# A change to a kernel

A Trainium2 kernel in raw Bass for eight cores. Each change is traced through the code before it is run; then its result is given, and at the end why.

## The inputs

From the reference program:

~~~python
D_MODEL = 1024
BATCH = 8
SEQ = 8192
DEPTH = 1
DEC_BATCH = 32
DEC_SEQ = 32
C_CONV = D_MODEL // 2
CONV_K = 31
C_SGU = D_MODEL // 2
SGU_GROUPS = 4
SGU_GROUP_DIM = C_SGU // SGU_GROUPS
SGU_CHUNK = 128
D_FF = int(math.ceil((8 * D_MODEL / 3) / 256) * 256)
N_IN = 2 * C_CONV + 2 * C_SGU + 2 * D_MODEL
EPS = 1e-6
def setup_inputs(seed: int = 0) -> dict:
    key = jax.random.key(seed)
    ks = jax.random.split(key, 24)
    f32 = jnp.float32
    nrm = lambda k, s, sc: jax.random.normal(k, s, f32) * sc
    return {
        "x_prompt": nrm(ks[0], (BATCH, SEQ, D_MODEL), 1.0),
        "x_sample": nrm(ks[1], (DEC_BATCH, DEC_SEQ, D_MODEL), 1.0),
        "cache_conv": nrm(ks[2], (DEPTH, DEC_BATCH, CONV_K - 1, C_CONV), 0.5),
        "g_mix": 1.0 + nrm(ks[3], (DEPTH, D_MODEL), 0.02),
        "w_in": nrm(ks[4], (DEPTH, D_MODEL, N_IN), D_MODEL ** -0.5),
        "b_in": nrm(ks[5], (DEPTH, N_IN), 0.02),
        "w_dw": nrm(ks[6], (DEPTH, CONV_K, C_CONV), CONV_K ** -0.5),
        "b_dw": nrm(ks[7], (DEPTH, C_CONV), 0.02),
        "ln_a_g": 1.0 + nrm(ks[8], (DEPTH, C_CONV), 0.02),
        "ln_a_b": nrm(ks[9], (DEPTH, C_CONV), 0.02),
        "w_a_out": nrm(ks[10], (DEPTH, C_CONV, D_MODEL), C_CONV ** -0.5),
        "b_a_out": nrm(ks[11], (DEPTH, D_MODEL), 0.02),
        "ln_v_g": 1.0 + nrm(ks[12], (DEPTH, C_SGU), 0.02),
        "ln_v_b": nrm(ks[13], (DEPTH, C_SGU), 0.02),
        "w_s": nrm(ks[14], (DEPTH, SGU_GROUPS, SGU_CHUNK, SGU_CHUNK), SGU_CHUNK ** -0.5),
        "b_s": 1.0 + nrm(ks[15], (DEPTH, SGU_GROUPS, SGU_CHUNK), 0.1),
        "w_b_out": nrm(ks[16], (DEPTH, C_SGU, D_MODEL), C_SGU ** -0.5),
        "w_o": nrm(ks[17], (DEPTH, D_MODEL, D_MODEL), 0.5 * D_MODEL ** -0.5),
        "g_ffn": 1.0 + nrm(ks[18], (DEPTH, D_MODEL), 0.02),
        "w_ffn_in": nrm(ks[19], (DEPTH, D_MODEL, 2 * D_FF), D_MODEL ** -0.5),
        "w_ffn_out": nrm(ks[20], (DEPTH, D_FF, D_MODEL), 0.5 * D_FF ** -0.5),
        "g_final": 1.0 + nrm(ks[21], (D_MODEL,), 0.02),
    }
~~~

## The kernel

This version passes the check below. Parts that the changes do not touch are left out, as marked.

~~~python
import numpy as np
from contextlib import ExitStack
import concourse.bass as bass
import concourse.mybir as mybir
from concourse.bass_utils import run_bass_kernel_spmd
F32 = mybir.dt.float32
BF16 = mybir.dt.bfloat16
AF = mybir.ActivationFunctionType
ALU = mybir.AluOpType
D = 1024
SEQ = 8192
NCORE = 8
CC = 512
CS = 512
KW = 31
DFF = 2816
NJ = DFF // 128
EPS = 1e-6
TP = 512
# ... lines 20 to 23 left out
        st.append(dict(name=name, src="w_in", nk=8, k0=0, cols=[(c0, 512)]))
    st.append(dict(name="b_out", src="w_b_out", nk=4, k0=0, cols=[(0, 1024)]))
    st.append(dict(name="a_out", src="w_a_out", nk=4, k0=0, cols=[(0, 1024)]))
    for h in range(2):
        st.append(dict(name=f"wo{h}", src="w_o", nk=8, k0=0, cols=[(h * 512, 512)]))
# ... lines 29 to 31 left out
    st.append(dict(name="fi5", src="w_ffn_in", nk=8, k0=0, cols=[(2560, 256), (DFF + 2560, 256)]))
# ... lines 33 to 57 left out
def build_program(n_prompt=SEQ // TP):
# ... lines 59 to 61 left out
    S = n_prompt
    ITERS = [[0, S]] + [[n] for n in range(1, n_prompt)]
    NIT = len(ITERS)
    SEQUENCE = [m for it in ITERS for m in it]
    SLOTS = {m: [0, 1, 2, 3] for m in range(n_prompt)}
    SLOTS[S] = [4]
# ... lines 68 to 87 left out
    def tiles(t):
        return [(m, i) for m in ITERS[t] for i in range(nt(m))]
# ... lines 90 to 95 left out
    cch = din("cch", [120, CC])
    g_mix = din("g_mix", [D])
    w_in = din("w_in", [D, 4096])
    b_in = din("b_in", [4096])
# ... lines 100 to 105 left out
    ln_v_g = din("ln_v_g", [CS])
    ln_v_b = din("ln_v_b", [CS])
    w_s = din("w_s", [4, 128, 128])
    b_s = din("b_s", [4, 128])
    w_b_out = din("w_b_out", [CS, D])
    w_o = din("w_o", [D, D])
    g_ffn = din("g_ffn", [D])
    w_ffn_in = din("w_ffn_in", [D, 2 * DFF])
    w_ffn_out = din("w_ffn_out", [DFF, D])
    g_final = din("g_final", [D])
# ... lines 116 to 125 left out
    def sb(name, shape, dt):
        return es.enter_context(nc.sbuf_tensor(name, list(shape), dt))
    def sem(name):
        return es.enter_context(nc.semaphore(name))
    with es:
# ... lines 131 to 135 left out
        RR = sb("RR", [128, NJ, 640], BF16)
        gl = sb("gl", [128, 4, 544], BF16)
        gls = sb("gls", [128, 4, 248], BF16)
        acc = sb("acc", [128, 4, 640], F32)
        glf = sb("glf", [128, 4, 128], F32)
        usb = sb("usb", [128, 4, 640], BF16)
        vhat = sb("vhat", [128, 2, CS], F32)
        vnf = sb("vnf", [128, CS], F32)
        vg = sb("vg", [128, 5, CS], BF16)
        ycsb = sb("ycsb", [128, 4, 640], BF16)
        yctm = sb("yctm", [128, 5, CC], BF16)
        sa = ycsb
        ybin = sb("ybin", [128, 4, 640], BF16)
        t1 = sb("t1", [128, 2, TP], BF16)
        stf = sb("stf", [128, CC], F32)
        hst = glf[:].rearrange("p a b -> p (a b)")
# ... lines 152 to 155 left out
        wsT = sb("wsT", [128, 4, 128], BF16)
        wsTb = sb("wsTb", [128, 4, 128], BF16)
        cst = sb("cst", [128, 4, 128], F32)
        csts = sb("csts", [128, 4, 128], F32)
        gvb = sb("gvb", [128, CS], F32)
        bvb = sb("bvb", [128, CS], F32)
        bsb = sb("bsb", [128, 4, 128], F32)
        gfb = sb("gfb", [128, D], F32)
        gnb = [sb("gmb", [128, D], F32), sb("gffb", [128, D], F32)]
# ... lines 165 to 167 left out
        bzb = sb("bzb", [128, CS], F32)
# ... lines 169 to 176 left out
        lnb = sb("lnb", [128, 2, 5], F32)
        ps = es.enter_context(nc.psum_tensor("ps", [128, 8, 512], F32))
        wsn = vhat[:, 0, :].rearrange("p (g s) -> p g s", s=128)
        wsTf = vhat[:, 1, :].rearrange("p (g s) -> p g s", s=128)
# ... lines 181 to 188 stand in the diff
                if d < n:
                    return home[:, d * 128:(d + 1) * 128]
                d -= n
        PSUM_STAGES = ("cst", "wdw", "wsm", "rowsum", "wss", "hist", "state", "xT", "gate", "lin",
                       "u", "v", "yt", "ga", "sgu", "sa", "gb", "ao", "bo", "wo", "hT2", "fg", "fu",
                       "fo0", "fo1", "conv")
        pe_ = {k: sem("pe_" + k) for k in PSUM_STAGES}
        ev_ = {k: sem("ev_" + k) for k in PSUM_STAGES}
        foq_ = [sem("pe_foq0"), sem("pe_foq1")]
        d_cst = sem("d_cst")
        d_late = sem("d_late")
        d_wss = sem("d_wss")
# ... lines 201 to 205 left out
        d_gm = sem("d_g_mix")
        d_xT = sem("d_xT")
        d_x0 = [sem("d_x0_%d" % i) for i in range(5)]
        d_wdw = sem("d_wdw")
        l_dgd = sem("l_diag_dve")
        l_dga = sem("l_diag_act")
# ... lines 212 to 217 stand in the diff
        c_idb = sem("c_idb")
        s_vb = sem("v_bias")
        l_mask = sem("l_mask")
        l_wsT = sem("l_wsT")
        l_cst = sem("l_cst")
        l_csts = sem("l_csts")
        l_zero2 = sem("l_zero2")
        l_mask2 = sem("l_mask2")
# ... lines 226 to 242 left out
        s_sg = sem("sgu_sum")
        s_mg = sem("merge_done")
        def early_hT2(t):
            return tiles(t)[:-4]
# ... lines 247 to 258 stand in the diff
            T2 = tiles(t)
            more = t + 1 < NIT
# ... lines 261 to 266 stand in the diff
            if t == 0:
                order += [("xT", m, i) for m, i in tiles(1)]
            order += [("yt", m, i) for m, i in T2]
            order += [("gb", m, i) for i in range(4, 8) for m in M]
            order += [("sa", m, i) for m in M for i in range(4)]
            order += [("bo", m, c) for c in range(8) for m in M]
            order += [("ao", m, c) for c in range(8) for m in M]
            if more:
                order += [("gate", m, i) for i in range(4) for m in ITERS[t + 1]]
            order += [("wo", m, 2 * i + h) for m, i in T2 for h in range(2)]
            if more:
                order += [("hT2", *x) for x in early_hT2(t)]
                order += [("lin", m, i) for i in range(4) for m in ITERS[t + 1]]
                order += [("hT2", *x) for x in T2 if x not in early_hT2(t)]
                order += [("v", m, i) for m, i in tiles(t + 1)]
                order += [("state", m, 0) for m in ITERS[t + 1] if m in STATES]
            else:
                order += [("hT2", *x) for x in T2]
            order += [(kind, m, j) for _, groups in FFN_STAGES for kind, j, _ in groups for m in M]
            order += [("fo0", m, i) for m, i in T2]
            if t == 0 and NIT > 2:
                order += [("xT", m, i) for m, i in tiles(2)]
            order += [("fo1", m, i) for m, i in T2]
        PLACE = {key: g for g, key in enumerate(order)}
        assert len(PLACE) == len(order)
        CNT = {}
        _seen = {}
        for key in order:
# ... lines 295 to 298 left out
        def bank(stage, m, i):
            return PLACE[stage, m, i] % 8
# ... lines 301 to 321 left out
        LOADS = [(-1, "a_gate"), (-1, "a_lin"), (-1, "v")]
# ... lines 323 to 332 left out
        def cast(g):
            return LOADS[g][0] <= keep_pass(LOADS[g][1])
# ... lines 335 to 337 left out
        CAST_LAST = max(g for g in range(len(LOADS)) if cast(g))
# ... lines 339 to 384 left out
        def x_groups(t):
            T2 = tiles(t)
            return [[x] for x in T2] if t == 0 else [T2]
# ... lines 388 to 395 left out
        def tensor_program(pe):
            taken = [0]
            def weights(t, name):
                g = LOAD_NO[t, name]
                pe.wait_ge(landing(g), ring_landed(g))
                return slot_view(g)
            def take_bank(stage, m, i):
                assert order[taken[0]] == (stage, m, i), (order[taken[0]], stage, m, i)
# ... lines 404 to 407 left out
                return bank(stage, m, i)
# ... lines 409 to 416 left out
            def project(stage, m, i, W, w0):
                b = take_bank(stage, m, i)
                h = hT[IT_OF[m] % 2]
                for kc in range(8):
                    ins = pe.matmul(psf(b, width(m)), lhsT=W[:, kc, w0:w0 + 128],
                                    rhs=h[:, kc, cols(m)], start=(kc == 0), stop=(kc == 7))
                ins.then_inc(pe_[stage], 1)
            def gate_groups(t, W):
                if t < 3:
                    pe.wait_ge(ev_["xT"], cnt("xT", *tiles(t)[-1]))
                else:
                    pe.wait_ge(d_xT, xT_landed(t))
                for i in range(4):
                    for m in ITERS[t]:
                        project("gate", m, i, W, i * 128)
            def lin_group(t, i, W):
                for m in ITERS[t]:
                    project("lin", m, i, W, i * 128)
            def history():
                pe.wait_ge(d_late, 16 * 3)
                b = take_bank("hist", 0, 0)
                for cc in range(4):
                    ins = pe.transpose(out=ps[:, b, cc * 120:(cc + 1) * 120],
                                       in_=hst[0:120, cc * 128:(cc + 1) * 128],
                                       identity=ident_f[0:120, 0:120])
                ins.then_inc(pe_["hist"], 1)
            def state_groups(t):
                for m in ITERS[t]:
                    if m in STATES:
                        pe.wait_ge(s_glf, 4 * (STATES.index(m) + 1))
                        b = take_bank("state", m, 0)
                        for cc in range(4):
                            ins = pe.transpose(out=ps[:, b, cc * 128:(cc + 1) * 128],
                                               in_=glf[:, cc, :], identity=ident_f[:])
                        ins.then_inc(pe_["state"], 1)
            def conv_diag(m):
                for cc in range(4):
                    pe.wait_ge(ev_["lin"], cnt("lin", m, cc))
                    b = take_bank("conv", m, cc)
                    T = width(m)
                    for k in range(KW):
                        if m == S:
                            rhs = gls[:, cc, 0:248].rearrange("p (s r) -> p s r", r=62)[:, :, k:k + 32]
                            out = psf(b, 128).rearrange("p (s r) -> p s r", r=32)
                        else:
                            rhs = gl[:, cc, k:k + T]
                            out = psf(b, T)
                        ins = pe.matmul(out, lhsT=diag(cc, k), rhs=rhs, start=(k == 0),
                                        stop=(k == KW - 1))
                    ins.then_inc(pe_["conv"], 1)
            def conv_rows(t):
                if t == 0:
                    pe.wait_ge(ev_["conv"], cnt("conv", ITERS[0][-1], 3))
# ... lines 470 to 477 left out
            def v_groups(t):
                W = weights(t - 1, "v")
                h = hT[t % 2]
                for m, i in tiles(t):
# ... lines 482 to 484 left out
                    if t == 0:
                        pe.matmul(psf(b), lhsT=ident_f[:], rhs=bzb[:], start=True, stop=False,
                                  skip_group_check=True)
                    for kc in range(8):
                        ins = pe.matmul(psf(b), lhsT=h[:, kc, tcol(m, i)], rhs=W[:, kc, :],
                                        start=False, stop=(kc == 7), skip_group_check=True)
                    ins.then_inc(pe_["v"], 1)
            def gb_groups(t, hh):
                W = weights(t, "gb%d" % hh)
                for i in range(4):
                    for m in ITERS[t]:
                        project("gb", m, hh * 4 + i, W, i * 128)
            pe.wait_ge(d_cst, 16 * len(VEC_ROWS))
            pe.wait_ge(c_idf, 1)
            b = take_bank("cst", 0, 0)
            pe.transpose(out=psf(b, 128), in_=vrows[:], identity=ident_f[:]).then_inc(pe_["cst"], 1)
            pe.wait_ge(d_wdw, 16)
            b = take_bank("wdw", 0, 0)
            for cc in range(4):
                ins = pe.transpose(out=ps[:, b, cc * 128:(cc + 1) * 128],
                                   in_=wdwr[:, cc * 128:(cc + 1) * 128], identity=ident_f[:])
            ins.then_inc(pe_["wdw"], 1)
# ... lines 507 to 535 stand in the diff
                ins = pe.transpose(out=ps[:, b, g * 128:(g + 1) * 128], in_=wsn[:, g, :],
                                   identity=ident_f[:])
            ins.then_inc(pe_["wss"], 1)
            for t in range(NIT):
                M = ITERS[t]
                h_now = hT[t % 2]
                if t == 0:
                    v_groups(0)
                W = weights(t, "u")
# ... lines 545 to 550 stand in the diff
                        for m in M:
                            project("ga", m, hh * 4 + i, W, i * 128)
                pe.wait_ge(ev_["wss"], 1)
                pe.wait_ge(l_wsT, 1)
                for m, i in tiles(t):
                    wsx = wsTb if m == S else wsT
                    pe.wait_ge(s_vg, tcnt(m, i))
                    b = take_bank("sgu", m, i)
                    for g in range(4):
                        ins = pe.matmul(ps[:, b, g * 128:(g + 1) * 128],
                                        lhsT=vg[:, SLOTS[m][i], g * 128:(g + 1) * 128],
# ... lines 562 to 571 left out
                for m in M:
                    for cc in range(4):
                        b = take_bank("sa", m, cc)
                        for i in range(nt(m)):
                            ins = pe.transpose(out=psb(b)[:, i * 128:(i + 1) * 128],
                                               in_=yctm[:, SLOTS[m][i], cc * 128:(cc + 1) * 128],
                                               identity=ident_b[:])
                        ins.then_inc(pe_["sa"], 1)
                Wb = weights(t, "b_out")
                pe.wait_ge(ev_["sgu"], cnt("sgu", *tiles(t)[-1]))
                for c in range(8):
                    for m in M:
                        b = take_bank("bo", m, c)
                        for kc in range(4):
                            ins = pe.matmul(psf(b, width(m)), lhsT=Wb[:, kc, c * 128:(c + 1) * 128],
                                            rhs=ybin[:, kc, cols(m)], start=(kc == 0), stop=(kc == 3))
                        ins.then_inc(pe_["bo"], 1)
                Wa = weights(t, "a_out")
                pe.wait_ge(ev_["sa"], cnt("sa", M[-1], 3))
# ... lines 591 to 598 left out
                    gate_groups(t + 1, weights(t, "a_gate"))
                W0 = weights(t, "wo0")
                W1 = weights(t, "wo1")
                pe.wait_ge(s_mg, 8 * (ORD[M[-1]] + 1))
                for m, i in tiles(t):
                    for h in range(2):
                        b = take_bank("wo", m, 2 * i + h)
                        W = W0 if h == 0 else W1
# ... lines 607 to 611 left out
                if t + 1 < NIT:
                    for m, k in early_hT2(t):
                        to_hT("hT2", m, k)
                    W = weights(t, "a_lin")
# ... lines 616 to 625 left out
                for name, groups in FFN_STAGES:
                    W = weights(t, name)
# ... lines 628 to 630 left out
                for h in range(2):
# ... lines 632 to 637 left out
                    for q in range(3):
                        W = weights(t, "fo%d%d" % (h, q))
                        nk = 8 if q < 2 else 6
                        pe.wait_ge(ev_["fu"], cnt("fu", M[-1], 8 * q + nk - 1))
# ... lines 642 to 652 left out
        def scalar_program(act):
            squares = []
            def square(which, m, i):
                k = SLOTS[m][i]
                if which == 0:
                    t = IT_OF[m]
                    if t == 0:
                        act.wait_ge(d_x0[k], 16)
                    else:
                        act.wait_ge(d_xst, 16 * t)
                    src = x_tile(m, i)
                else:
                    st, c = ("wo", cnt("wo", m, 2 * i + 1)) if which == 1 else ("fo1", cnt("fo1", m, i))
                    act.wait_ge(ev_[st], c)
                    src = xa[:, k, :]
                if len(squares) >= 2:
                    act.wait_ge(sq_[squares[-2][0]], squares[-2][1])
                act.activation(out=junk[:, len(squares) % 2, :], in_=src, func=AF.Square,
                               accum_out=ss[:, which, k:k + 1]).then_inc(sq_[which], 1)
                squares.append((which, tcnt(m, i)))
            def root(which, group):
                (m, i), (m1, i1) = group[0], group[-1]
                a, b = SLOTS[m][i], SLOTS[m1][i1] + 1
                act.wait_ge(sq_[which], tcnt(m1, i1))
                act.activation(out=sd[:, which, a:b], in_=ss[:, which, a:b], func=AF.Sqrt,
                               scale=1.0 / D, bias=epst[:]).then_inc(sd_[which], 1)
            def from_hT(stage, m, i):
                act.wait_ge(pe_[stage], cnt(stage, m, i))
                act.activation(out=hT[IT_OF[m] % 2][:, :, tcol(m, i)],
                               in_=psb(bank(stage, m, i)).rearrange("p (k t) -> p k t", t=128),
                               func=AF.Copy).then_inc(ev_[stage], 1)
# ... lines 684 to 714 left out
            def gate_sigmoids(t):
                for i in range(4):
                    for m in ITERS[t]:
                        gated("gate", m, i, RR[:, 16 + i, cols(m)], AF.Sigmoid, col("b_in", 4 + i))
            def history():
                act.wait_ge(pe_["hist"], 1)
                b = bank("hist", 0, 0)
                for cc in range(4):
                    ins = act.activation(
                        out=gls[:, cc, 0:248].rearrange("p (s r) -> p s r", r=62)[:, :, 0:30],
                        in_=ps[:, b, cc * 120:(cc + 1) * 120].rearrange("p (s r) -> p s r", r=30),
                        func=AF.Copy)
                ins.then_inc(ev_["hist"], 1)
            def state_rows(t):
                for m in ITERS[t]:
                    if m in STATES:
                        act.wait_ge(pe_["state"], cnt("state", m, 0))
                        if STATES.index(m) == 1:
                            act.wait_ge(d_state, 16 * (4 if STATES[0] == S else 1))
                        act.activation(out=stf[:], in_=psf(bank("state", m, 0)),
                                       func=AF.Copy).then_inc(ev_["state"], 1)
            def gb_sigmoids(t, hh):
                for i in range(4):
                    for m in ITERS[t]:
                        c = hh * 4 + i
                        gated("gb", m, c, RR[:, 8 + c, cols(m)], AF.Sigmoid, col("b_in", 24 + c))
            def conv_bias(m):
                for cc in range(4):
                    gated("conv", m, cc, ycsb[:, cc, cols(m)], AF.Identity, col("b_dw", cc))
            def v_bias(t):
                for m, i in tiles(t):
                    prev = bank_free("v", m, i)
                    act.wait_ge(prev[0], prev[1])
                    act.activation(out=psf(bank("v", m, i)), in_=bzb[:], func=AF.Copy).then_inc(s_vb, 1)
            def x_transposes(t):
                for m, i in tiles(t):
# ... lines 751 to 784 stand in the diff
            for d in range(2, 4 * KW, 3):
# ... lines 786 to 797 stand in the diff
                "p (g t) -> p g t", t=128), func=AF.Copy).then_inc(ev_["wss"], 1)
            for t in range(NIT):
                M = ITERS[t]
                T2 = tiles(t)
                if t > 0:
                    for m, i in tiles(t - 1):
                        square(2, m, i)
                    root(2, tiles(t - 1))
                if t == 0:
                    v_rows(0)
                for m in M:
# ... lines 809 to 814 stand in the diff
                for hh in range(2):
                    for i in range(4):
                        for m in M:
                            c = hh * 4 + i
                            gated("ga", m, c, RR[:, c, cols(m)], AF.Sigmoid, col("b_in", 16 + c))
# ... lines 820 to 829 left out
                for m in M:
                    for cc in range(4):
                        act.wait_ge(pe_["sa"], cnt("sa", m, cc))
                        act.activation(out=sa[:, cc, cols(m)],
                                       in_=psb(bank("sa", m, cc))[:, 0:width(m)],
                                       func=AF.Silu, scale=col("ln_a_g", cc),
                                       bias=col("ln_a_b", cc)).then_inc(ev_["sa"], 1)
                if t + 1 < NIT:
                    gate_sigmoids(t + 1)
                for m, i in T2:
                    square(1, m, i)
                    root(1, [(m, i)])
# ... lines 842 to 847 left out
                if t + 1 < NIT:
                    v_rows(t + 1)
                    state_rows(t + 1)
# ... lines 851 to 857 left out
                if t + 2 < NIT:
                    root(0, tiles(t + 2))
                    act.wait_ge(pe_["fu"], cnt("fu", M[-1], NJ - 1))
# ... lines 861 to 868 left out
        def vector_program(dve):
            tap = {t: 0 for t in range(1, NIT)}
            def conv_to(t, upto):
                while t in tap and tap[t] < upto:
# ... lines 873 to 887 left out
                    if k == KW - 1:
                        dve.wait_ge(pe_["ao"], cnt("ao", ITERS[t - 1][-1], 7))
# ... lines 890 to 892 left out
            def normal(which, m, i):
                k = SLOTS[m][i]
# ... lines 895 to 902 left out
                dve.scalar_tensor_tensor(out=htm[:, g % 4, :], in0=src, scalar=rs_[:, which, k:k + 1],
                                         in1=gnb[which][:], op0=ALU.mult,
                                         op1=ALU.mult).then_inc(s_htm[which], 1)
            def inverse(which, group, n):
                (m, i), (m1, i1) = group[0], group[-1]
                a, b = SLOTS[m][i], SLOTS[m1][i1] + 1
# ... lines 909 to 912 left out
                inverse(0, g, XROOT[g[0]])
                for m, i in g:
                    normal(0, m, i)
            def y_normal(t, steps):
# ... lines 917 to 924 stand in the diff
                    if steps:
                        conv_to(t + 1, min(TAPS, tap[t + 1] + steps))
            def stats(which, stage, m, i, src):
                k = SLOTS[m][i]
# ... lines 929 to 932 left out
            def ln_finish(which, m, i):
                k, n = SLOTS[m][i], tcnt(m, i)
# ... lines 935 to 941 left out
            def glu(t):
                for m in ITERS[t]:
                    if 0 < m < S:
                        dve.tensor_copy(out=gl[:, :, 0:30], in_=gl[:, :, TP:TP + 30]).then_inc(
                            s_halo, 1)
                        dve.wait_ge(s_halo, m)
                for i in range(4):
                    for m in ITERS[t]:
                        T = width(m)
                        dve.wait_ge(pe_["lin"], cnt("lin", m, i))
                        dve.wait_ge(ev_["gate"], cnt("gate", m, i))
                        b = bank("lin", m, i)
                        sig = RR[:, 16 + i, cols(m)]
                        if m in STATES:
                            k = STATES.index(m)
                            if k == 1:
                                dve.wait_ge(pe_["state"], 1)
                            dve.scalar_tensor_tensor(
                                out=glf[:, i, :], in0=ps[:, b, T - 128:T], scalar=col("b_in", i),
                                in1=RR[:, 16 + i, c0(m) + T - 128:c0(m) + T], op0=ALU.add,
                                op1=ALU.mult).then_inc(s_glf, 1)
                            dve.wait_ge(s_glf, 4 * k + i + 1)
                        if m == S:
                            dst = gls[:, i, 0:248].rearrange("p (s r) -> p s r", r=62)[:, :, 30:62]
                            v4 = lambda a: a.rearrange("p (s r) -> p s r", r=32)
                        else:
                            dst = gl[:, i, 30:30 + T]
                            v4 = lambda a: a
                        dve.scalar_tensor_tensor(out=dst, in0=v4(psf(b, T)), scalar=col("b_in", i),
                                                 in1=v4(sig), op0=ALU.add,
                                                 op1=ALU.mult).then_inc(ev_["lin"], 1)
            def gated_v(m, i, t):
                k = SLOTS[m][i]
# ... lines 975 to 978 left out
                if m == S:
                    dve.tensor_tensor(out=vnf[:], in0=vh, in1=gvb[:], op=ALU.mult).then_inc(s_vnf, 1)
                    dve.wait_ge(s_vnf, 1)
                    dve.tensor_copy(out=vg[:, k, :], in_=vnf[:]).then_inc(s_vg, 1)
                    dve.wait_ge(s_vg, tcnt(m, i))
                    dve.tensor_tensor(out=vnf[:], in0=vnf[:], in1=bvb[:], op=ALU.add).then_inc(s_vn2, 1)
                else:
                    dve.tensor_tensor(out=vg[:, k, :], in0=vh, in1=gvb[:], op=ALU.mult).then_inc(s_vg, 1)
            def v_rows(t):
                T2 = tiles(t)
                for m, i in T2:
                    stats(0, "v", m, i, psf(bank("v", m, i)))
# ... lines 991 to 995 left out
            dve.memset(vrows[:], 0.0).then_inc(c_mem, 1)
            dve.memset(ones_f[:], 1.0).then_inc(c_mem, 1)
            dve.memset(wdwr[:], 0.0).then_inc(c_mem, 1)
            dve.memset(epst[:], EPS).then_inc(c_mem, 1)
            dve.memset(gl[:, :, 0:30], 0.0).then_inc(c_mem, 1)
            dve.wait_ge(c_idf, 1)
            dve.tensor_copy(out=ident_b[:], in_=ident_f[:]).then_inc(c_idb, 1)
            dve.wait_ge(c_mem, 5)
# ... lines 1004 to 1009 stand in the diff
                    cc, k = d // KW, d % KW
                    dve.tensor_scalar(out=diag(cc, k), in0=ident_f[:], scalar1=wcol[:, cc, k:k + 1],
# ... lines 1012 to 1023 stand in the diff
                    out=cst[:, g, :], in0=ps[:, b, g * 128:(g + 1) * 128],
                    scalar=col("ln_v_b", g), in1=bsb[:, g, :], op0=ALU.mult, op1=ALU.add)
                if g < 3:
                    ins.then_inc(l_cst, 1)
            ins.then_inc(ev_["rowsum"], 1)
            dve.wait_ge(l_cst, 3)
            dve.wait_ge(ev_["rowsum"], 1)
            for q in range(4):
                dve.tensor_copy(out=csts[:, :, 32 * q:32 * q + 32],
                                in_=cst[:, :, 0:32]).then_inc(l_csts, 1)
            for t in range(NIT):
                M = ITERS[t]
                T2 = tiles(t)
                h_now = hT[t % 2]
                if t == 0:
                    v_rows(0)
                if t == 0:
# ... lines 1041 to 1044 left out
                for m, i in T2:
                    cstx = csts if m == S else cst
                    dve.wait_ge(pe_["sgu"], cnt("sgu", m, i))
                    dve.wait_ge(l_csts, 4)
                    b = bank("sgu", m, i)
# ... lines 1050 to 1054 left out
                    if t > 0:
                        dve.wait_ge(pe_["bo"], cnt("bo", ITERS[t - 1][-1], 7))
                    dve.tensor_tensor(out=ybin[:, :, tcol(m, i)],
                                      in0=psf(b).rearrange("p (g t) -> p g t", t=128),
                                      in1=usb[:, :, tcol(m, i)], op=ALU.mult).then_inc(ev_["sgu"], 1)
                for a, (m, i) in enumerate(T2):
                    stats(1, "yt", m, i, psb(bank("yt", m, i))[:, 0:512])
# ... lines 1062 to 1064 left out
                for c in range(8):
                    for m in M:
                        dve.wait_ge(pe_["bo"], cnt("bo", m, c))
                        dve.wait_ge(ev_["gb"], cnt("gb", m, c))
                        dve.tensor_tensor(out=h_now[:, c, cols(m)],
                                          in0=psf(bank("bo", m, c), width(m)),
                                          in1=RR[:, 8 + c, cols(m)], op=ALU.mult).then_inc(
                                              ev_["bo"], 1)
                for c in range(8):
                    for m in M:
# ... lines 1075 to 1078 left out
                        dve.wait_ge(ev_["ga"], cnt("ga", m, c))
                        dve.scalar_tensor_tensor(out=t1[:, tb, 0:T], in0=psf(bank("ao", m, c), T),
                                                 scalar=col("b_a_out", c), in1=RR[:, c, cols(m)],
                                                 op0=ALU.add, op1=ALU.mult).then_inc(ev_["ao"], 1)
                        dve.wait_ge(ev_["ao"], n)
# ... lines 1084 to 1089 stand in the diff
                        dve.wait_ge(d_xa, 16 * t)
                    for h in range(2):
                        dve.wait_ge(pe_["wo"], cnt("wo", m, 2 * i + h))
                        dve.tensor_tensor(out=xa[:, k, h * 512:(h + 1) * 512],
                                          in0=psf(bank("wo", m, 2 * i + h)),
# ... lines 1095 to 1098 left out
                if t + 1 < NIT:
                    glu(t + 1)
                    v_rows(t + 1)
                for name, groups in FFN_STAGES:
                    if name[:2] == "fu":
                        conv_to(t + 1, 14 * int(name[2]) + 6)
                    for kind, j, _ in groups:
                        if kind == "fu":
                            for m in M:
# ... lines 1108 to 1110 left out
                                dve.tensor_tensor(out=RR[:, j, cols(m)],
                                                  in0=psf(bank("fu", m, j), width(m)),
                                                  in1=RR[:, j, cols(m)], op=ALU.mult).then_inc(
# ... lines 1114 to 1117 left out
                for h in range(2):
                    conv_to(t + 1, 90 if h == 0 else 108)
                    for m, i in T2:
                        k = SLOTS[m][i]
                        st = "fo%d" % h
                        dve.wait_ge(pe_[st], cnt(st, m, i))
                        dve.tensor_tensor(out=xa[:, k, h * 512:(h + 1) * 512],
                                          in0=psf(bank(st, m, i)),
# ... lines 1126 to 1128 left out
        def gpsimd_program(pool):
# ... lines 1130 to 1132 left out
            def load_xa(t):
                if t == 0:
                    for m, i in tiles(0):
                        src = xs[:, :] if m == S else xp[i * 128:(i + 1) * 128, :]
                        pool.dma_start(out=xa[:, SLOTS[m][i], :], in_=src).then_inc(
                            d_x0[SLOTS[m][i]], 16)
                    return
                pool.wait_ge(d_yout, 16 * tcnt(*tiles(t - 1)[-1]))
                pool.dma_start(out=xa[:, 0:4, :], in_=rows_of(xs, xp, ITERS[t][0])).then_inc(d_xa, 16)
            def load_xst(t):
                if t > 1:
                    pool.wait_ge(s_htm[0], tcnt(*tiles(t - 1)[-1]))
                pool.dma_start(out=xst[:], in_=rows_of(xs, xp, ITERS[t][0])).then_inc(d_xst, 16)
            def cast_in(g):
                if g >= 4:
                    s_, v_ = slot_read(g - 4)
                    pool.wait_ge(s_, v_)
                    if kept(g - 4):
                        pool.wait_ge(d_wout[g % 4], kept_done(g - 4))
                s = stage_of(g)
                for k0, k1, w0, wn, at in cast_parts(g):
                    r0 = (s["k0"] + k0) * 128
                    src = dram_in[s["src"]][r0:r0 + (k1 - k0) * 128, w0:w0 + wn]
                    pool.dma_start(out=slot_view(g)[:, k0:k1, at:at + wn],
                                   in_=src.rearrange("(k p) n -> p k n", p=128)).then_inc(
                                       d_cast[g % 4], 16)
            def store_state(t):
                for m in ITERS[t]:
                    if m not in STATES:
                        continue
                    pool.wait_ge(ev_["state"], STATES.index(m) + 1)
                    if m == S:
# ... lines 1165 to 1169 left out
            load_xa(0)
            pool.wait_ge(c_mem, 2)
            pool.affine_select(out=ident_f[:], in_=ones_f[:], pattern=[[-1, 128]],
                               compare_op=ALU.is_equal, fill=0.0, base=0,
# ... lines 1174 to 1190 stand in the diff
                if cast(g):
                    cast_in(g)
            for t in range(NIT):
                if 0 < t < NIT - 2:
# ... lines 1195 to 1200 stand in the diff
                for m, i in tiles(t):
                    pool.wait_ge(s_yfin, tcnt(m, i))
                    dst = ys[:, :] if m == S else yp[m * TP + i * 128:m * TP + (i + 1) * 128, :]
                    pool.dma_start(out=dst, in_=xa[:, SLOTS[m][i], :]).then_inc(d_yout, 16)
# ... lines 1205 to 1209 left out
        def sync_program(sp):
            sp.wait_ge(c_mem, 1)
            for name, (r0, n) in VEC_ROWS.items():
                src = dram_in[name].rearrange("(n p) -> n p", p=128)
                sp.dma_start(out=vrows[r0:r0 + n, :], in_=src).then_inc(d_cst, 16)
            def ring_in(g):
# ... lines 1216 to 1218 left out
                sp.wait_ge(s_, v_)
                if kept(g - 4):
                    sp.wait_ge(d_wout[g % 4], kept_done(g - 4))
                f = KEEP_OF[s["name"]]
                if LOADS[g][0] == LOADS[f][0] + 1:
                    sp.wait_ge(d_wout[f % 4], kept_done(f))
                sp.dma_start(out=ring[:, g % 4, 0:w], in_=wscr[s["idx"], :, 0:w]).then_inc(
                    d_ring[g % 4], 16)
            def keep(g):
                s = stage_of(g)
                w = s["nk"] * s["ncol"]
# ... lines 1230 to 1243 stand in the diff
                    keep(held)
                    held = None
                if kept(g):
                    held = g
            for k in range(4):
                sp.wait_ge(d_wout[k], kept_done(max(g for g in range(CAST_LAST + 1)
                                                    if g % 4 == k and kept(g))))
            sp.wait_ge(d_yout, 16 * tcnt(*tiles(NIT - 1)[-1]))
            sp.wait_ge(d_state, 16 * 5)
            sp.wait_ge(d_svo, 16)
# ... lines 1254 to 1275 left out
def make_in_maps(inputs):
    f = lambda a: np.ascontiguousarray(np.asarray(a, dtype=np.float32))
    shared = {
        "g_mix": f(inputs["g_mix"][0]), "w_in": f(inputs["w_in"][0]), "b_in": f(inputs["b_in"][0]),
# ... lines 1280 to 1312 left out
~~~

## The check

Each version is built for the chip and then run in the instruction-level simulator with its race detector on. The run must end, and the outputs must be finite and agree with the reference within bounds. A version can fail by a data race, a semaphore race, a deadlock, NaN or inf, wrong values, a read of memory that it has not written, or a refusal by the build. The simulator fills memory that was never written with NaN and refuses most reads of bytes that still belong to an earlier tile.

## Change 1, to the kernel above

~~~diff
--- before.py
+++ after.py
@@ -181,8 +181,8 @@
         wdwr = stf
         def flat16(t):
             return t[:].rearrange("p a b -> p (a b)")
-        DIAG_HOME = [(acc[:].rearrange("p a b -> p (a b)").bitcast(BF16), 40), (flat16(ybin), 20),
-                     (flat16(yctm), 20), (flat16(vg), 20), (flat16(usb), 20), (flat16(t1), 8)]
+        DIAG_HOME = [(acc[:].rearrange("p a b -> p (a b)").bitcast(BF16), 40), (flat16(RR), 80),
+                     (flat16(t1), 8)]
         def diag(cc, k):
             d = cc * KW + k
             for home, n in DIAG_HOME:
@@ -212,6 +212,7 @@
         d_yout = sem("d_yout")
         d_state = sem("d_state")
         d_cb = sem("d_cb")
+        d_gb = sem("d_g_ffn_final")
         d_svo = sem("d_svo")
         c_mem = sem("c_mem")
         c_idf = sem("c_idf")
@@ -247,12 +248,10 @@
         STATES = [m for m in SEQUENCE if m in (LAST, S)]
         order = [("cst", 0, 0), ("wdw", 0, 0)]
         order += [("xT", m, i) for m, i in tiles(0)]
+        order.append(("wsm", 0, 0))
         order += [("gate", m, i) for i in range(4) for m in ITERS[0]]
-        order.append(("hist", 0, 0))
+        order += [("hist", 0, 0), ("rowsum", 0, 0)]
         order += [("lin", m, i) for i in range(4) for m in ITERS[0]]
-        order += [("wsm", 0, 0), ("rowsum", 0, 0)]
-        order += [("conv", m, i) for m in ITERS[0] for i in range(4)]
-        order += [("state", m, 0) for m in ITERS[0] if m in STATES]
         order.append(("wss", 0, 0))
         for t in range(NIT):
             M = ITERS[t]
@@ -261,6 +260,9 @@
             if t == 0:
                 order += [("v", m, i) for m, i in T2]
             order += [("u", m, i) for m in M for i in range(4)]
+            if t == 0:
+                order += [("conv", m, i) for m in M for i in range(4)]
+                order += [("state", m, 0) for m in M if m in STATES]
             order += [("ga", m, i) for i in range(8) for m in M]
             order += [("sgu", m, i) for m, i in T2]
             order += [("gb", m, i) for i in range(4) for m in M]
@@ -507,29 +509,23 @@
             pe.wait_ge(c_idb, 1)
             for m, i in tiles(0):
                 to_hT("xT", m, i)
-            gate_groups(0, weights(-1, "a_gate"))
-            history()
-            W = weights(-1, "a_lin")
-            for i in range(4):
-                lin_group(0, i, W)
             pe.wait_ge(l_mask, 1)
             b = take_bank("wsm", 0, 0)
             for g in range(4):
                 ins = pe.transpose(out=ps[:, b, g * 128:(g + 1) * 128], in_=wsn[:, g, :],
                                    identity=ident_f[:])
             ins.then_inc(pe_["wsm"], 1)
+            gate_groups(0, weights(-1, "a_gate"))
+            history()
             pe.wait_ge(ev_["wsm"], 1)
             b = take_bank("rowsum", 0, 0)
             for g in range(4):
                 ins = pe.matmul(ps[:, b, g * 128:(g + 1) * 128], lhsT=ones_f[:],
                                 rhs=wsTf[:, g, :], start=True, stop=True)
             ins.then_inc(pe_["rowsum"], 1)
-            pe.wait_ge(l_dgd, 83)
-            pe.wait_ge(l_dga, 41)
-            pe.wait_ge(ev_["hist"], 1)
-            for m in ITERS[0]:
-                conv_diag(m)
-            state_groups(0)
+            W = weights(-1, "a_lin")
+            for i in range(4):
+                lin_group(0, i, W)
             pe.wait_ge(l_mask2, 1)
             b = take_bank("wss", 0, 0)
             for g in range(4):
@@ -545,6 +541,13 @@
                 for m in M:
                     for i in range(4):
                         project("u", m, i, W, i * 128)
+                if t == 0:
+                    pe.wait_ge(l_dgd, 83)
+                    pe.wait_ge(l_dga, 41)
+                    pe.wait_ge(ev_["hist"], 1)
+                    for m in M:
+                        conv_diag(m)
+                    state_groups(0)
                 for hh in range(2):
                     W = weights(t, "ga%d" % hh)
                     for i in range(4):
@@ -751,34 +754,31 @@
                     act.wait_ge(s_htm[0], tcnt(m, i))
                     act.dma_start_transpose(out=hT[t % 2][:, :, tcol(m, i)],
                                             in_=htm[:, HSLOT["xT", m, i] % 4, :]).then_inc(d_xT, 16)
+            act.dma_start(out=gnb[0][:], in_=g_mix.partition_broadcast(128)).then_inc(d_gm, 16)
             act.wait_ge(c_mem, 3)
             act.dma_start(out=wdwr[0:KW, :], in_=w_dw).then_inc(d_wdw, 16)
-            act.dma_start(out=gnb[0][:], in_=g_mix.partition_broadcast(128)).then_inc(d_gm, 16)
-            act.dma_start(out=wsn[:], in_=w_s.rearrange("g t s -> t g s")).then_inc(d_late, 16)
-            act.dma_start(out=hst[0:120, :], in_=cch).then_inc(d_late, 16)
-            act.dma_start(out=bzb[:], in_=b_in[1536:2048].partition_broadcast(128)).then_inc(
-                d_late, 16)
+            act.wait_ge(c_mem, 5)
+            for g in x_groups(0):
+                for m, i in g:
+                    square(0, m, i)
+                root(0, g)
             act.wait_ge(pe_["cst"], 1)
             act.activation(out=vcol[:], in_=psf(bank("cst", 0, 0), 128), func=AF.Copy).then_inc(
                 ev_["cst"], 1)
             act.wait_ge(pe_["wdw"], 1)
             act.activation(out=wcol[:], in_=ps[:, bank("wdw", 0, 0), :].rearrange(
                 "p (c k) -> p c k", k=128)[:, :, 0:32], func=AF.Copy).then_inc(ev_["wdw"], 1)
-            act.wait_ge(ev_["cst"], 1)
-            act.wait_ge(c_mem, 5)
-            for g in x_groups(0):
-                for m, i in g:
-                    square(0, m, i)
-                root(0, g)
             for m, i in tiles(0):
                 from_hT("xT", m, i)
+            act.wait_ge(pe_["wsm"], 1)
+            act.activation(out=wsTf[:], in_=ps[:, bank("wsm", 0, 0), :].rearrange(
+                "p (g t) -> p g t", t=128), func=AF.Copy).then_inc(ev_["wsm"], 1)
+            act.wait_ge(ev_["cst"], 1)
+            gate_sigmoids(0)
+            act.dma_start(out=gvb[:], in_=ln_v_g.partition_broadcast(128)).then_inc(d_cb, 16)
             act.dma_start(out=bsb[:], in_=b_s.rearrange("g t -> (g t)").partition_broadcast(
                 128)).then_inc(d_cb, 16)
-            act.dma_start(out=gvb[:], in_=ln_v_g.partition_broadcast(128)).then_inc(d_cb, 16)
             act.dma_start(out=bvb[:], in_=ln_v_b.partition_broadcast(128)).then_inc(d_cb, 16)
-            act.dma_start(out=gfb[:], in_=g_final.partition_broadcast(128)).then_inc(d_cb, 16)
-            act.dma_start(out=gnb[1][:], in_=g_ffn.partition_broadcast(128)).then_inc(d_cb, 16)
-            gate_sigmoids(0)
             history()
             act.wait_ge(ev_["wdw"], 1)
             act.wait_ge(c_idf, 1)
@@ -786,12 +786,6 @@
                 cc, k = d // KW, d % KW
                 act.activation(out=diag(cc, k), in_=ident_f[:], func=AF.Copy,
                                scale=wcol[:, cc, k:k + 1]).then_inc(l_dga, 1)
-            act.wait_ge(pe_["wsm"], 1)
-            act.activation(out=wsTf[:], in_=ps[:, bank("wsm", 0, 0), :].rearrange(
-                "p (g t) -> p g t", t=128), func=AF.Copy).then_inc(ev_["wsm"], 1)
-            conv_bias(ITERS[0][0])
-            conv_bias(ITERS[0][1])
-            state_rows(0)
             act.wait_ge(d_late, 16 * 3)
             act.wait_ge(pe_["wss"], 1)
             act.activation(out=wsTb[:], in_=ps[:, bank("wss", 0, 0), :].rearrange(
@@ -809,6 +803,11 @@
                     for i in range(4):
                         gated("u", m, i, usb[:, i, cols(m)], AF.Identity, col("b_in", 8 + i))
                 if t == 0:
+                    act.dma_start(out=gnb[1][:], in_=g_ffn.partition_broadcast(128)).then_inc(d_gb, 16)
+                    act.dma_start(out=gfb[:], in_=g_final.partition_broadcast(128)).then_inc(d_gb, 16)
+                    conv_bias(M[0])
+                    conv_bias(M[1])
+                    state_rows(0)
                     for m, i in tiles(1):
                         square(0, m, i)
                     root(0, tiles(1))
@@ -917,8 +916,6 @@
                 inverse(2, tiles(t), t + 1)
                 for m, i in tiles(t):
                     k = SLOTS[m][i]
-                    if (m, i) == tiles(0)[0]:
-                        dve.wait_ge(d_cb, 16 * 5)
                     dve.scalar_tensor_tensor(out=xa[:, k, :], in0=xa[:, k, :],
                                              scalar=rs_[:, 2, k:k + 1], in1=gfb[:], op0=ALU.mult,
                                              op1=ALU.mult).then_inc(s_yfin, 1)
@@ -1004,6 +1001,10 @@
             dve.wait_ge(d_gm, 16)
             for g in x_groups(0):
                 x_normal(g)
+            dve.wait_ge(ev_["wsm"], 1)
+            dve.wait_ge(pe_["wsm"], 1)
+            dve.memset(wsn[:], 0.0).then_inc(l_zero2, 1)
+            dve.tensor_copy(out=wsT[:], in_=wsTf[:]).then_inc(l_wsT, 1)
             dve.wait_ge(ev_["wdw"], 1)
             for d in range(4 * KW):
                 if d % 3 != 2:
@@ -1012,12 +1013,8 @@
                                       scalar2=None, op0=ALU.mult).then_inc(l_dgd, 1)
             dve.wait_ge(ev_["cst"], 1)
             glu(0)
-            dve.wait_ge(ev_["wsm"], 1)
-            dve.wait_ge(pe_["wsm"], 1)
-            dve.memset(wsn[:], 0.0).then_inc(l_zero2, 1)
-            dve.tensor_copy(out=wsT[:], in_=wsTf[:]).then_inc(l_wsT, 1)
             dve.wait_ge(pe_["rowsum"], 1)
-            dve.wait_ge(d_cb, 16 * 5)
+            dve.wait_ge(d_cb, 16 * 3)
             b = bank("rowsum", 0, 0)
             for g in range(4):
                 ins = dve.scalar_tensor_tensor(
@@ -1084,6 +1081,8 @@
                         dve.wait_ge(ev_["bo"], cnt("bo", m, c))
                         dve.tensor_tensor(out=h_now[:, c, cols(m)], in0=t1[:, tb, 0:T],
                                           in1=h_now[:, c, cols(m)], op=ALU.add).then_inc(s_mg, 1)
+                if t == 0:
+                    dve.wait_ge(d_gb, 16 * 2)
                 for m, i in T2:
                     k = SLOTS[m][i]
                     if t > 0 and i == 0:
@@ -1174,17 +1173,18 @@
                                channel_multiplier=1).then_inc(c_idf, 1)
             for g in range(4):
                 cast_in(g)
-            load_xst(1)
             pool.wait_ge(d_late, 16 * 3)
             pool.affine_select(out=wsn[:], in_=wsn[:], pattern=[[0, 4], [-1, 128]],
                                compare_op=ALU.is_ge, fill=0.0, base=0,
                                channel_multiplier=1).then_inc(l_mask, 1)
-            for g in range(4, CAST_LAST + 1):
-                if g == 6:
-                    pool.wait_ge(d_wss, 16 * 4)
-                    pool.affine_select(out=wsn[:], in_=wsn[:], pattern=[[0, 4], [-1, 128]],
-                                       compare_op=ALU.is_ge, fill=0.0, base=0,
-                                       channel_multiplier=1).then_inc(l_mask2, 1)
+            pool.wait_ge(d_wss, 16 * 4)
+            pool.affine_select(out=wsn[:], in_=wsn[:], pattern=[[0, 4], [-1, 128]],
+                               compare_op=ALU.is_ge, fill=0.0, base=0,
+                               channel_multiplier=1).then_inc(l_mask2, 1)
+            for g in range(4, 1 + max(g for g in range(len(LOADS)) if LOADS[g][0] == 0)):
+                if LOADS[g] == (0, "gb0"):
+                    load_xst(1)
+                if LOADS[g] == (0, "b_out"):
                     store_state(0)
                 if LOADS[g] == (0, "fg1") and NIT > 2:
                     load_xst(2)
@@ -1195,6 +1195,9 @@
                     load_xst(t + 2)
                 if t + 1 < NIT:
                     store_state(t + 1)
+                for g in range(CAST_LAST + 1):
+                    if 0 < LOADS[g][0] == t and cast(g):
+                        cast_in(g)
                 if S in ITERS[t]:
                     pool.wait_ge(s_vn2, 1)
                     pool.dma_start(out=svo[:, :], in_=vnf[:]).then_inc(d_svo, 16)
@@ -1230,14 +1233,16 @@
                 sp.wait_ge(d_cast[g % 4], ring_landed(g))
                 sp.dma_start(out=wscr[s["idx"], :, 0:w], in_=ring[:, g % 4, 0:w]).then_inc(
                     d_wout[g % 4], 16)
+            sp.wait_ge(d_x0[SLOTS[S][0]], 16)
+            sp.dma_start(out=wsn[:], in_=w_s.rearrange("g t s -> t g s")).then_inc(d_late, 16)
+            sp.dma_start(out=hst[0:120, :], in_=cch).then_inc(d_late, 16)
+            sp.dma_start(out=bzb[:], in_=b_in[1536:2048].partition_broadcast(128)).then_inc(d_late, 16)
+            sp.wait_ge(l_zero2, 1)
+            for q in range(4):
+                sp.dma_start(out=wsn[32 * q:32 * q + 32, :, 32 * q:32 * q + 32],
+                             in_=w_s[:, 0:32, 0:32].rearrange("g t s -> t g s")).then_inc(d_wss, 16)
             held = None
             for g in range(len(LOADS)):
-                if g == 3:
-                    sp.wait_ge(l_zero2, 1)
-                    for q in range(4):
-                        sp.dma_start(out=wsn[32 * q:32 * q + 32, :, 32 * q:32 * q + 32],
-                                     in_=w_s[:, 0:32, 0:32].rearrange("g t s -> t g s")).then_inc(
-                                         d_wss, 16)
                 if not cast(g):
                     ring_in(g)
                 if held is not None:
~~~

### Trace

1. The hunks, in order.
 - `DIAG_HOME`: 124 diagonal blocks now live in `acc` (40), `RR` (80) and `t1` (8); `ybin`, `yctm`, `vg` and `usb` are dropped.
 - New semaphore `d_gb`.
 - `order`: `wsm` goes after `xT`, `rowsum` after `hist` and before `lin`; `conv` and `state` go after `u` of pass 0. This moves PSUM banks.
 - Tensor program: the same moves of `wsm`, `rowsum`, `conv_diag` and `state_groups`.
 - Scalar program: `gnb[0]` DMA first; the `wsn`, `hst` and `bzb` DMAs removed; squares before `vcol`; `wsTf` evacuation before the gate sigmoids; `gfb` and `gnb[1]` DMAs, `conv_bias` and `state_rows` after `u`.
 - Vector program: `d_cb` 5 becomes 3; the mask work and `wsT` copy precede the diagonals and `glu(0)`; a `d_gb` wait before the `wo` adds; the `y_normal` wait removed.
 - Pool: both mask selects before the casts; `load_xst(1)` at `gb0`; `store_state(0)` at `b_out`; a loop for casts of later passes added in the pass loop.
 - Sync: the three `d_late` DMAs and the four `d_wss` DMAs run ahead of the ring loop.

2. Diagonal homes. Capacity is 40 + 80 + 8 = 128, for 4·31 = 124 blocks. `RR` is 22·640 = 14080 elements, and 80·128 = 10240 = 16·640, so the diagonals take rows 0 to 15. Do they meet the gate sigmoids? Those write `RR[:, 16 + i, ...]`, rows 16 to 19, so they are disjoint. The first overwrite of rows 0 to 7 is the `ga` sigmoid, which follows `conv_bias(M[0])` and `conv_bias(M[1])` on the scalar queue, and these need every `pe_["conv"]` count. `t1` is first written in the merge, far behind `conv` through `ao`. `acc` is used for pass-1 taps, after `glu(1)` fills their input. The aliasing closes.

3. `usb` and `vg` in pass 0. `u` is evacuated to `usb`, and `v` to `vg`, before `conv` now reads its diagonals. Neither buffer holds diagonals any more, so the new sequence does not destroy them.

4. `hst` is `glf`. The sync DMA fills it under `d_late`, and `history()` waits `d_late` for 48 before its transposes. The writer `glu(0)` for S waits `pe_["lin"]`, whose matmuls come after `history()` on the tensor queue. The Trainium skill's TensorE page says MATMULs start and complete in program order, so that write is behind the read.

5. `wsn` chain. Sync waits `d_x0[4]`, issues three DMAs (48); pool selects and gives `l_mask`; the tensor engine transposes; scalar fills `wsTf`; vector waits `ev_["wsm"]` and `pe_["wsm"]`, clears `wsn` and gives `l_zero2`; sync issues four block DMAs (64); pool selects again and gives `l_mask2`. Does this loop back on itself? The vector part needs only `x_normal`, which needs squares and roots placed ahead of everything else on scalar. It is acyclic.

6. Constants. `gvb`, `bsb` and `bvb` give 48 on `d_cb`, matching `16 * 3`. `gnb[1]` and `gfb` give 32 on `d_gb`, matching `16 * 2`, awaited before `wo`; the `y_normal` read of `gfb` is later on the same vector queue, so the removed wait is covered.

7. Banks, from `return PLACE[stage, m, i] % 8`. `ITERS[0]` is `[0, S]` and pass 0 has five tiles (`SLOTS` 0 to 3 and 4). Places: `cst` 0, `wdw` 1, `xT` 2 to 6, `wsm` 7, `gate` 8 to 15 (four times two), `hist` 16, `rowsum` 17, `lin` 18 to 25, `wss` 26.
 - First `gate`, place 8, bank 0, needs `cst` evacuated: scalar does that before its gate work.
 - Last `gate`, place 15, bank 7, needs `wsm` evacuated: scalar does that ahead of `gate_sigmoids(0)`.
 - `hist` 16 (bank 0) and `rowsum` 17 (bank 1) need gates 8 and 9, evacuated by scalar.
 - `lin` 18 to 23 take banks 2 to 7, after gates 10 to 15.
 - `lin` 24 is (0, 3), bank 0, after `hist`; scalar evacuates that.
 - `lin` 25 is (S, 3): 25 % 8 = 1, the bank of `rowsum` (17 % 8 = 1).

8. Who frees bank 1 after `rowsum`? The only evacuation is the vector loop writing `cst` from `ps[:, b, ...]`, ending in `ins.then_inc(ev_["rowsum"], 1)`. Can vector reach it before the last `lin`? After the change vector runs `dve.wait_ge(ev_["cst"], 1)`, then `glu(0)`, then `dve.wait_ge(pe_["rowsum"], 1)`. Inside `glu(0)`, the last trip is i = 3, m = S, with `dve.wait_ge(pe_["lin"], cnt("lin", m, i))`, a value of 8. `pe_["lin"]` is raised by `project` on the eighth group only.

9. Tensor side. `lin_group(0, 3, W)` runs m = 0 (place 24), then m = S (place 25). `project` begins with `take_bank`. Its middle lines are left out, as is the definition of `bank_free`. The scalar code shows the form: `prev = bank_free("v", m, i)` then `act.wait_ge(prev[0], prev[1])`, a semaphore and value for the previous occupant. For place 25 that occupant is `rowsum`, whose evacuation signal is `ev_["rowsum"]`. So the tensor engine waits for `ev_["rowsum"]` with seven `lin` groups done, while vector waits for the eighth before it can raise it.

10. Could either wait be satisfied elsewhere? Nothing else shown raises `ev_["rowsum"]`, and no other engine runs `glu` or the `lin` groups. In the old order `rowsum` stood after all `lin` groups, and its next bank user was a later `conv` group with no part in `glu(0)`; vector finished `glu(0)` freely. The new order puts a vector-evacuated bank eight places ahead of a group that vector must see first. Had `take_bank` no such wait, (S, 3) would overwrite row sums not yet read, so no reading makes the sequence sound.

11. The remaining places. Pool's `store_state(0)` at `b_out` needs `state`, which needs `u`, already loaded as one of the first passes' casts or soon after; no earlier cycle shows. `conv` then `state` on the tensor queue wait `l_dgd` 83 and `l_dga` 41, which match 83 and 41 blocks of 124. These are never reached if `lin` stalls.

12. Ranking. The bank-1 cycle is met during setup, before any output, and does not depend on timing: tensor stops at `take_bank("lin", S, 3)`, vector inside `glu(0)` at `pe_["lin"]` ≥ 8, and scalar, pool and sync then starve behind them. The buffers touched earlier close in steps 2 to 6. The forecast is a deadlock; the residual doubt is the left-out body of `take_bank`.

Verdict before the run: it deadlocks (chance of passing: 4 in 100).

### Result

The version deadlocked.

~~~text
DeadlockException: Deadlock detected!
simulate(): machine quiescent with 5 timeline(s) still parked — deadlock:
  Core 0: PE waits for DVE, DVE waits for PE.
  Core 0: PE is stuck at I-255 (EventSemaphore, just before kernel.py:423): ev_rowsum (Sem129) is 0 and must be >= 1. DVE I-23775 (TensorScalarPtr, kernel.py:1020) would add 1, but comes 10 instructions after I-23765, where DVE is stuck.
  Core 0: DVE is stuck at I-23765 (EventSemaphore, just before kernel.py:956): pe_lin (Sem109) is 7 and must be >= 8. PE I-263 (Matmult, kernel.py:423) would add 1, but comes 8 instructions after I-255, where PE is stuck; 60 more instructions would add to it.
  Core 0: SP is stuck at I-33361 (EventSemaphore, just before kernel.py:1234): d_cast1 (Sem158) is 32 and must be >= 64. PL I-33040 (DMACopy, kernel.py:1155) would add 16, but comes 2 instructions after I-33038, where PL is stuck; 11 more instructions would add to it.
  Core 0: PL is stuck at I-33038 (EventSemaphore, just before kernel.py:1155): pe_lin (Sem109) is 7 and must be >= 8. PE I-263 (Matmult, kernel.py:423) would add 1, but comes 8 instructions after I-255, where PE is stuck; 60 more instructions would add to it.
  Core 0: ACT is stuck at I-20179 (EventSemaphore, just before kernel.py:791): pe_wss (Sem104) is 0 and must be >= 1. PE I-269 (Matmult, kernel.py:532) would add 1, but comes 14 instructions after I-255, where PE is stuck.
~~~

## Trying a fix

Steps 8 and 9 found this: PE I-255 is the bank-1 wait for `ev_rowsum` at 0, DVE I-23765 the wait for `pe_lin` 8 at 7. The repair must free bank 1 before `glu(0)`; moving that call on DVE keeps the new tensor order.

~~~diff
--- before.py
+++ after.py
@@ -1013,5 +1013,4 @@
                                       scalar2=None, op0=ALU.mult).then_inc(l_dgd, 1)
             dve.wait_ge(ev_["cst"], 1)
-            glu(0)
             dve.wait_ge(pe_["rowsum"], 1)
             dve.wait_ge(d_cb, 16 * 3)
@@ -1024,4 +1023,5 @@
                     ins.then_inc(l_cst, 1)
             ins.then_inc(ev_["rowsum"], 1)
+            glu(0)
             dve.wait_ge(l_cst, 3)
             dve.wait_ge(ev_["rowsum"], 1)
~~~

The row-sum evacuation needs `pe_rowsum`, `ev_cst` and 48 on `d_cb`. Their producers wait for the gate groups and `wsTf`, not for `glu(0)`, so `lin` (S, 3) can take bank 1 and `glu(0)` follows. No count or space changes. The risk is a second fault hidden so far: the moved `conv` groups or diagonals in `RR`. The printed waits close these, but several slot and bank helpers are left out. Chance of passing: 84 in 100.

The patched version passed the check.

The run confirms that emptying bank 1 before `glu(0)` cures the deadlock; the patched version was not run on a chip. It gives up starting `glu(0)` before the row sums and the `d_cb` loads are ready. "The repair must free bank 1 before `glu(0)`" is false: moving `rowsum` back behind all `lin` groups, in `order` and on PE, would also break the cycle, at the price of that part of the change.

## Why change 1 failed

The rule comes from the code and the message: engines execute their waits in program order, so an increment that stands behind its own engine's stuck wait cannot release the other engine. The same semaphore waits would stall a chip (not run).

In the original kernel `glu(0)` also came first, but `rowsum` followed all `lin` groups, at place 25. Its bank's next user was a `conv` group at place 33, which `glu(0)` does not need.

The trace in hindsight. The forecast of a deadlock was right. Steps 7 to 9 decided it. The message names no places or banks; those come from `order` and explain why PE waits there.

Step 1 is false in "both mask selects before the casts": the first four casts, `for g in range(4):`, still precede both selects, which stand before the casts from 4 on.

Step 5 is false in "needs only `x_normal`": that vector part also waits `ev_["wsm"]` and `pe_["wsm"]`. The squares are not "ahead of everything else on scalar" either, since the `gnb[0]` and `wdwr` DMAs and two `c_mem` waits precede them.

Step 8 is false in "on the eighth group only": `project` raises `pe_["lin"]` once per group, and the eighth group brings the value to 8.

Step 9 inferred the wait in `take_bank` from the scalar code's use of `bank_free`; the message confirms it. Step 11's timing of the `u` load is a guess, and step 2's use of `acc` rests on left-out lines. In step 3, no printed wait puts every write of `usb` and `vg` before `conv` reads its diagonals; the step's conclusion stands because neither buffer holds diagonals any more. The patched version passed, so the check found no second fault behind the deadlock.

To carry over. When a reordering moves a stage ahead of others in a rotating bank order, find the stage that next takes its bank. Then check that the engine emptying the bank does not first wait, in its own program order, for that later stage or for anything that comes after it on the waiting engine.
